# A change to a kernel

A Trainium2 kernel in raw Bass. Each change is traced through the code before it is run; then its result is given, and at the end why.

## The inputs

From the reference program:

~~~python
D_MODEL = 1024
BATCH = 1
SEQ = 128
DEPTH = 2
DEC_BATCH = 1
DEC_SEQ = 256
PAST_LEN = 128
GRID_W = 64
N_EVEN = (DEPTH + 1) // 2
N_ODD = DEPTH // 2
EPS = 1e-6
GLA_HEADS = 4
GLA_DK = 64
GLA_DV = 128
GLA_LOWRANK = 16
GLA_GATE_TEMP = 16.0
GLA_CHUNK = 64
ATT_HEADS = 8
ATT_KV_HEADS = 2
ATT_GROUP = ATT_HEADS // ATT_KV_HEADS
ATT_HD = 64
WINDOW = 128
ATT_BLOCK = 128
ROPE_BASE = 10000.0
ROPE_AXIS_DIMS = ATT_HD // 2
NEG = -1e30
IN_WIDTHS = (GLA_HEADS * GLA_DK, GLA_HEADS * GLA_DK, GLA_HEADS * GLA_DV, GLA_HEADS * GLA_DV,
             ATT_HEADS * ATT_HD, ATT_KV_HEADS * ATT_HD, ATT_KV_HEADS * ATT_HD, 2 * GLA_LOWRANK)
IN_WIDTH = sum(IN_WIDTHS)
IN_SPLITS = tuple(int(v) for v in np.cumsum(IN_WIDTHS)[:-1])
MIX_WIDTH = GLA_HEADS * GLA_DV + ATT_HEADS * ATT_HD
RWKV_HEAD = 64
RWKV_HEADS = D_MODEL // RWKV_HEAD
W_LORA = 64
A_LORA = 64
G_LORA = 128
RWKV_LN_EPS = 64e-5
N_GROUPS = 4
EXP_PER_GROUP = 4
N_EXPERTS = N_GROUPS * EXP_PER_GROUP
TOP_K = 2
~~~

The reference program's inputs, by name, type and shape:

~~~text
x_prompt: float32 [1, 128, 1024]
x_sample: float32 [1, 256, 1024]
c: float32 [1, 1024]
cache_attn_k: float32 [1, 1, 128, 2, 64]
cache_attn_v: float32 [1, 1, 128, 2, 64]
state_gla: float32 [1, 1, 2, 4, 64, 128]
state_rwkv: float32 [1, 1, 2, 16, 64, 64]
c_ctx: float32 [1024]
ada_w: float32 [2, 1024, 6144]
ada_b: float32 [2, 6144]
norm_mix: float32 [2, 1024]
norm_ffn: float32 [2, 1024]
norm_out: float32 [1024]
ev_w_in: float32 [1, 1024, 2336]
ev_w_out: float32 [1, 1024, 1024]
gla_dec_w: float32 [1, 2, 16, 256]
gla_dec_b: float32 [1, 2, 256]
gla_norm: float32 [1, 128]
att_sink: float32 [1, 8]
rw_mu: float32 [1, 6, 1024]
rw_wr: float32 [1, 1024, 1024]
rw_wk: float32 [1, 1024, 1024]
rw_wv: float32 [1, 1024, 1024]
rw_wo: float32 [1, 1024, 1024]
rw_w0: float32 [1, 2, 1024]
rw_w1: float32 [1, 2, 1024, 64]
rw_w2: float32 [1, 2, 64, 1024]
rw_a0: float32 [1, 2, 1024]
rw_a1: float32 [1, 2, 1024, 64]
rw_a2: float32 [1, 2, 64, 1024]
rw_g1: float32 [1, 1024, 128]
rw_g2: float32 [1, 128, 1024]
rw_kk: float32 [1, 1024]
rw_ka: float32 [1, 1024]
rw_rk: float32 [1, 16, 64]
rw_lnx_w: float32 [1, 1024]
rw_lnx_b: float32 [1, 1024]
moe_w_grp: float32 [2, 1024, 4]
moe_b_grp: float32 [2, 4]
moe_w_exp: float32 [2, 1024, 16]
moe_b_exp: float32 [2, 16]
moe_w_gate: float32 [2, 16, 1024, 512]
moe_w_up: float32 [2, 16, 1024, 512]
moe_w_down: float32 [2, 16, 512, 1024]
~~~

## The kernel

This version passes the check below. Parts that the changes do not touch are left out, as marked.

~~~python
from contextlib import ExitStack
import numpy as np
import concourse.bass as bass
from concourse import mybir
F32 = mybir.dt.float32
I32 = mybir.dt.int32
ALU = mybir.AluOpType
ACT = mybir.ActivationFunctionType
AX = mybir.AxisListType.X
P = 128
D = 1024
KC = D // P
CTX, LAT = 128, 256
T = CTX + LAT
STREAMS = ((0, 0, CTX), (1, CTX, T))
TILE = 2048
RING = 6
MC = 6 * KC
HD = 64
CH = 64
NCH = T // CH
GH, GV = 4, 128
AH, AKV = 8, 2
LR = 16
IN_W = 2336
NE, NG, EPG, FE = 16, 4, 4, 512
CAP = 96
SLOTS = 2 * T
EPS = 1e-6
LN_EPS = 64e-5
HALF_DECAY = float(np.exp(-0.5))
N_ADA = 2 * MC // 2
N_IN = 10
N_OUT = 4
N_MOE = NE * 6
AT_ADA = 0
AT_IN = AT_ADA + N_ADA
AT_OUT = AT_IN + N_IN
AT_MOE0 = AT_OUT + N_OUT
AT_RKV = AT_MOE0 + N_MOE
AT_LORA = AT_RKV + 12
AT_GATE = AT_LORA + 1
AT_WO = AT_GATE + 1
AT_MOE1 = AT_WO + 4
N_TILES = AT_MOE1 + N_MOE
V_COND = 0
V_ADA_B = V_COND + 2 * KC
V_NMIX = V_ADA_B + 2 * MC
V_NFFN = V_NMIX + 2 * KC
V_NOUT = V_NFFN + 2 * KC
V_MU = V_NOUT + KC
V_PAIR = V_MU + 6 * KC
PAIR_VECS = 9
V_GNORM = V_PAIR + PAIR_VECS * KC
V_DECB = V_GNORM + 1
V_N = V_DECB + 4
LEVELS = (1, 2, 4, 8, 16, 32)
C_ID = 0
C_ONES = C_ID + P
C_HEADS = C_ONES + P
C_INCL = C_HEADS + P
C_STRICT = C_INCL + 2 * CH
C_LEV = C_STRICT + 2 * CH
C_LEV1T = C_LEV + (len(LEVELS) - 1) * 2 * CH
C_BLOCK = C_LEV1T + 2 * CH
C_I32 = C_BLOCK + CH
C_I64 = C_I32 + 32
C_KEEP = C_I64 + CH
C_MASK = C_KEEP + T
C_COS = C_MASK + 2 * T
C_SIN = C_COS + LAT
C_PERM = C_SIN + LAT
C_TINY = C_PERM + HD
C_N = C_TINY + 1
# ... lines 75 to 82 left out
    def put(at, m):
        c[:64, at:at + CH] = m
        c[64:, at:at + CH] = m
# ... lines 86 to 121 left out
def router_constants():
    c = np.zeros((P, SLOTS + P), np.float32)
    c[:, :SLOTS] = np.arange(SLOTS)
    c[:, SLOTS:] = np.arange(P)[:, None] < np.arange(P)[None, :]
    return c
class Order:
    def __init__(self, eng, sem, past=None):
        self.eng, self.sem, self.past, self.n, self.at = eng, sem, past, 0, 0
    def __call__(self, ins):
        self.inc(ins)
        self.wait()
    def inc(self, ins):
        ins.then_inc(self.sem, 1)
        self.n += 1
    def wait(self):
        self.eng.wait_ge(self.sem, self.at + self.n)
        if self.past is not None:
            self.eng.sem_inc(self.past, 1)
    def enter(self, i, per):
        self.start, self.per = self.n, per
        self.at = i * per
    def leave(self, turns):
        assert self.n - self.start == self.per, self.n - self.start
        self.n = self.start + self.per * turns
        self.at = 0
def build(nc, xT, cst, rcst, vec, sinkr, ckT, cv, zgla, zrwkv, wrt, brt, dec2, wa2, wstream,
          yT, kT_out, vT_out, gla_out, rwkv_out):
    ctx = ExitStack()
    def sb(name, words):
        return ctx.enter_context(nc.sbuf_tensor(name, [P, words], F32))
    def sem(name):
        return ctx.enter_context(nc.semaphore(name))
    with ctx:
        ring = sb("ring", RING * TILE)
        XT_ = sb("XT", KC * T)
        HT_ = sb("HT", KC * T)
        C = sb("consts", C_N)
        V = sb("vecs", V_N)
        MOD = sb("mod", 2 * MC * 2)
        GAIN = sb("gain", 2 * 2 * KC * 2)
        SINK = sb("sink", AH)
        A = sb("arena", 30880)
        ps = ctx.enter_context(nc.psum_tensor("ps", [P, 8 * 512], F32))
        XT = XT_[:, :].rearrange("p (k t) -> p k t", k=KC)
        HT = HT_[:, :].rearrange("p (k t) -> p k t", k=KC)
# ... lines 167 to 171 left out
        def bank(b, cols=T, at=0):
            return ps[:, b * 512 + at:b * 512 + at + cols]
        def area(at, words, **dims):
            v = A[:, at:at + words]
            if not dims:
                return v
            names = " ".join(dims)
            return v.rearrange(f"p ({names}) -> p {names}", **dims)
# ... lines 180 to 203 left out
        def tile_in(pe, n, i=0):
            pe.wait_ge(w_in[n % RING], i * 16 + 16 * (n // RING + 1))
        def tile(n, **dims):
            names = " ".join(dims)
            return ring[:, n % RING * TILE:(n % RING + 1) * TILE].rearrange(f"p ({names}) -> p {names}", **dims)
        def linear(pe, at, chunks, rhs, ready, freed, rhs_wait=None, last_of=2, first=0):
            if rhs_wait is not None:
                pe.wait_ge(*rhs_wait)
            for m in chunks:
# ... lines 213 to 226 left out
        SC = area(0, 2 * KC, k=KC, c=2)
        ROWS = area(2 * KC, N_ADA * 256)
        with nc.Block() as block:
            @block.sync
            def _(sp):
                stream(sp, AT_IN + RING)
# ... lines 233 to 282 left out
        def norm_block(l, w, end, save=None):
            n = norms[0]
            norms[0] += 1
            RS, VAR = area(0, T), area(T, T)
            with nc.Block() as block:
                @block.sync
                def _(sp):
                    stream(sp, end)
# ... lines 291 to 312 left out
                def _(pe):
                    pe.wait_ge(s_sqs, n + 1)
                    pe.matmul(bank(0), ones, RS, start=True, stop=True).then_inc(s_ss, 1)
                @block.vector
                def _(dve):
                    for k in range(1, KC):
                        dve.wait_ge(s_sq, n * KC + k + 1)
                        dve_o(dve.tensor_tensor(RS, HT[:, 0, :] if k == 1 else RS, HT[:, k, :], ALU.add))
                    dve.sem_inc(s_sqs, 1)
                    dve.wait_ge(s_ss, n + 1)
                    dve.tensor_scalar(VAR, bank(0), 1.0 / D, EPS, ALU.mult, ALU.add).then_inc(s_var, 1)
                    dve.wait_ge(s_sd, n + 1)
                    dve_o(dve.reciprocal(RS, VAR))
                    for k in range(KC):
                        dve.tensor_tensor(HT[:, k, :], XT[:, k, :], RS, ALU.mult).then_inc(s_xn, 1)
        norm_block(0, 0, AT_IN + RING)
        a_ = [0]
        def take(words):
            a_[0] += words
            return a_[0] - words
        QG = area(take(2 * T), 2 * T, c=2, t=T)
        KG = area(take(2 * T), 2 * T, c=2, t=T)
        GVT = area(take(4 * T), 4 * T, h=4, t=T)
        SG = area(take(4 * T), 4 * T, h=4, t=T)
        at_aq = take(8 * T)
        AQK = area(at_aq, 8 * T, h=8, t=T)
        AK = area(take(2 * T), 2 * T, h=2, t=T)
        AVT = area(take(T), T)
        LRT = area(take(T), T)
        VR = area(take(T), T, a=3, d=P)
        GVR = area(take(2 * NCH * GV), 2 * NCH * GV, r=2, n=NCH, v=GV)
        LD = area(take(4 * T), 4 * T, r=2, d=2, t=T)
        CK = area(take(2 * P), 2 * P, h=2, t=P)
        CV = area(take(P), P, h=2, e=HD)
        DEC = area(take(4 * P), 4 * P)
        at_tmp = a_[0]
        OT = HT
# ... lines 350 to 352 left out
            def _(sp):
                sp.dma_start(CK[0:HD], ckT).then_inc(s_side, 16)
                sp.dma_start(CV, cv).then_inc(s_side, 16)
                sp.dma_start(DEC[0:2 * LR, :], dec2).then_inc(s_side, 16)
                stream(sp, AT_OUT + N_OUT)
                sp.wait_ge(s_side, 48)
            @block.tensor
            def _(pe):
                linear(pe, AT_IN, range(18), HT, s_in, s_in_ev)
                tile_in(pe, AT_IN + 9)
                pe.wait_ge(s_in_ev, 11)
                w = tile(AT_IN + 9, k=KC, c=256)
                for k in range(KC):
                    mm = pe.matmul(bank(2)[0:2 * LR, :], w[:, k, 0:2 * LR], HT[:, k, :], start=k == 0, stop=k == KC - 1)
                mm.then_inc(s_in, 1)
# ... lines 368 to 394 left out
        ROT = area(at_tmp, 10 * LAT, h=10, t=LAT)
        Z_ = area(at_tmp + 10 * LAT, 4 * T, r=2, d=2, t=T)
        E_ = area(at_tmp + 10 * LAT + 4 * T, 4 * T, r=2, d=2, t=T)
# ... lines 398 to 455 left out
            def _(pool):
                pass
# ... lines 458 to 475 left out
        NU = len(units)
        S = area(at_tmp, 3 * T, b=3, t=T)
        PR = area(at_tmp + 3 * T, 3 * T, b=3, t=T)
        PTR = area(at_tmp + 6 * T, 2 * T, b=2, t=T)
        ST = area(at_tmp + 8 * T, 8 * NU, u=NU, v=8)
# ... lines 481 to 484 left out
            def keys(b):
                return CTX if b < 0 else T
            @block.tensor
            def _(pe):
                def scores(u):
                    h, b = units[u]
                    kv = h // (AH // AKV)
                    if u >= 3:
                        pe.wait_ge(s_scr, u - 2)
                    if b < 0:
                        mm = pe.matmul(bank(u % 3, CTX), AQK[0:HD, h, 0:CTX], AK[0:HD, kv, 0:CTX], start=True, stop=True)
                    else:
                        q = AQK[0:HD, h, CTX + P * b:CTX + P * b + P]
                        pe.matmul(bank(u % 3, P), q, CK[0:HD, kv, :], start=True, stop=True)
                        mm = pe.matmul(bank(u % 3, LAT, P), q, AK[0:HD, kv, CTX:T], start=True, stop=True)
                    mm.then_inc(s_sc, 1)
                def turn(u):
                    pe.wait_ge(s_pn, u + 1)
                    if u >= 2:
                        pe.wait_ge(s_ptc, u - 1)
                    for a in range(keys(units[u][1]) // P):
                        mm = pe.transpose(bank(3 + u % 2, P, P * a), PR[:, u % 3, P * a:P * a + P], ident)
                    mm.then_inc(s_pt, 1)
                def mix(u):
                    h, b = units[u]
                    kv = h // (AH // AKV)
                    pe.wait_ge(s_ptc, u + 1)
                    if u >= 2:
                        pe.wait_ge(s_aoc, u - 1)
                    vs = [VR[:, 0, HD * kv:HD * kv + HD]] if b < 0 else \
                        [CV[:, kv, :], VR[:, 1, HD * kv:HD * kv + HD], VR[:, 2, HD * kv:HD * kv + HD]]
                    o = bank(5 + u % 2, P)[HD * (h % 2):HD * (h % 2) + HD]
                    for a, v in enumerate(vs):
                        mm = pe.matmul(o, v, PTR[:, u % 2, P * a:P * a + P], start=a == 0, stop=a == len(vs) - 1)
                    mm.then_inc(s_ao, 1)
# ... lines 520 to 529 left out
                def exps(u):
                    h, b = units[u]
                    n = keys(b)
                    act.wait_ge(s_nm, u + 1)
                    if u >= 3:
                        act.wait_ge(s_pt, u - 2)
                    act.activation(ST[:, u, 3:4], SINK[:, h:h + 1], ACT.Exp, bias=ST[:, u, 1:2])
                    act.activation(PR[:, u % 3, 0:n], S[:, u % 3, 0:n], ACT.Exp, bias=ST[:, u, 1:2],
                                   accum_out=ST[:, u, 2:3]).then_inc(s_p, 1)
                def store_turned(u):
                    n = keys(units[u][1])
                    act.wait_ge(s_pt, u + 1)
                    if u >= 2:
                        act.wait_ge(s_ao, u - 1)
                    act.activation(PTR[:, u % 2, 0:n], bank(3 + u % 2, n), ACT.Copy).then_inc(s_ptc, 1)
                def store_out(u):
                    h, b = units[u]
                    act.wait_ge(s_ao, u + 1)
                    p0, t0 = HD * (h % 2), 0 if b < 0 else CTX + P * b
                    act.activation(OT[p0:p0 + HD, 4 + h // 2, t0:t0 + P], bank(5 + u % 2, P)[p0:p0 + HD],
                                   ACT.Copy).then_inc(s_aoc, 1)
# ... lines 551 to 574 left out
                def back(u):
                    n = keys(units[u][1])
                    dve.wait_ge(s_p, u + 1)
                    dve_o(dve.tensor_tensor(ST[:, u, 4:5], ST[:, u, 2:3], ST[:, u, 3:4], ALU.add))
                    dve_o(dve.reciprocal(ST[:, u, 5:6], ST[:, u, 4:5]))
                    dve.tensor_scalar(PR[:, u % 3, 0:n], PR[:, u % 3, 0:n], ST[:, u, 5:6], None,
                                      ALU.mult).then_inc(s_pn, 1)
# ... lines 582 to 587 left out
        B = area(take(4 * T), 4 * T, r=2, d=2, t=T)
# ... lines 589 to 591 left out
        KN = area(take(4 * T), 4 * T, r=2, d=2, t=T)
        KD = area(take(4 * T), 4 * T, r=2, d=2, t=T)
        KDR = area(take(4 * T), 4 * T, r=2, d=2, n=NCH, k=HD)
        QA = [area(at, 4 * T, r=2, d=2, n=NCH, i=CH) for at in (at_qa0, take(4 * T))]
        TOT = area(take(4 * NCH), 4 * NCH, r=2, d=2, n=NCH)
        EBT = area(take(4 * NCH), 4 * NCH, r=2, d=2, n=NCH)
        ZVG = area(take(4 * 2 * NCH * GV), 4 * 2 * NCH * GV, g=2, r=2, x=2 * NCH, v=GV)
        ZFG = area(take(4 * GV), 4 * GV, r=2, d=2, v=GV)
        OF = area(take(8 * T), 8 * T, d=2, h=4, t=T)
        assert a_[0] <= 30880
        LANES = ((0, (2, 3, 4, 5)), (1, (5, 4, 3, 2)), (0, (0, 1)), (1, (1, 0)))
        def lanes_at(s):
            return [(a, d, n[s]) for a, (d, n) in enumerate(LANES) if s < len(n)]
        FIRST = (0, 4, 8, 10)
# ... lines 606 to 613 left out
        with nc.Block() as block:
            def flat(v):
                return v.rearrange("p r d t -> p (r d t)")
            @block.sync
            def _(sp):
                for r in range(2):
                    for g, h in enumerate(halves):
                        sp.dma_start(ZVG[h, g, r, 0:2], zgla[r][h]).then_inc(s_zin, 16)
                sp.wait_ge(s_zin, 64)
            @block.gpsimd
            def _(pool):
                for s in range(4):
                    for a, d, n in lanes_at(s):
                        for g in range(2):
                            h = halves[1 - g]
                            pool_g(pool.tensor_copy(ZVG[h, g, :, FIRST[s] + a], GVR[h, :, n]))
            @block.vector
            def _(dve):
# ... lines 632 to 669 left out
                for r in range(2):
                    dve.wait_ge(s_am, r + 1)
                    m = C[:, C_INCL:C_INCL + 2 * CH].rearrange("p (d i) -> p d i", d=2).unsqueeze(2)
                    for g in range(2):
                        h = halves[1 - g]
                        last = dve.tensor_tensor(
                            QA[g][h, r], ps[h, 1024 * r:1024 * r + 2 * T].rearrange("p (d n i) -> p d n i", d=2, n=NCH),
                            m[h].broadcast_to([HD, 2, NCH, CH]), ALU.mult)
                    last.then_inc(s_ams, 1)
                    dve.tensor_copy(KDR[:, r], ps[:, 2048 + 1024 * r:2048 + 1024 * r + 2 * T].rearrange(
# ... lines 680 to 716 left out
            def _(pe):
                pe.wait_ge(s_qk, 1)
                for r in range(2):
                    for which in range(2):
                        for d in range(2):
                            for n in range(NCH):
                                for hp in range(2):
                                    h = slice(HD * hp, HD * hp + HD)
                                    i = slice(CH * n, CH * n + CH)
                                    c = 1024 * r + 2048 * which + T * d + CH * n
                                    o = ps[halves[1 - hp], c:c + CH]
# ... lines 728 to 775 left out
            def _(act):
                act.wait_ge(s_go2, 1)
                act.activation(SQ4, O4, ACT.Square).then_inc(s_gsq, 1)
                act.wait_ge(s_gv, 1)
                act.activation(SQ4, SQ4, ACT.Sqrt).then_inc(s_gsd, 1)
            @block.tensor
            def _(pe):
                pe.wait_ge(s_gsq, 1)
                for h in range(4):
                    mm = pe.matmul(bank(h), ones, SQ4[:, T * h:T * h + T], start=True, stop=True)
                mm.then_inc(s_gss, 1)
# ... lines 787 to 790 left out
                def _(sp):
                    stream(sp, end)
                @block.tensor
                def _(pe):
                    linear(pe, at, range(8), src, s_o, s_oc)
                @block.vector
                def _(dve):
                    for m in range(KC):
                        dve.wait_ge(s_o, m + 1)
                        if m % 2 == 1:
                            dve.sem_inc(w_used, 1)
                        for c, a, b in STREAMS:
                            last = dve.scalar_tensor_tensor(out=XT[:, m, a:b], in0=bank(m)[:, a:b],
                                                            scalar=mod[:, l, 2, m, c:c + 1], in1=XT[:, m, a:b],
                                                            op0=ALU.mult, op1=ALU.add)
                        last.then_inc(s_oc, 1)
        out_block(0, AT_OUT, OT, AT_OUT + N_OUT + RING, "mixer0_out")
        def moe_block(l, at, end):
            tag = f"moe{l}_"
            m0 = 2 * T
            ACC = area(m0, KC * T, k=KC, t=T)
            r0 = m0 + KC * T
            WR = area(r0, KC * 20, k=KC, e=20)
            BR = area(r0 + 160, 20)
            LG = area(r0 + 180, 60, a=3, e=20)
            RW = area(r0 + 240, 3 * 64, a=3, e=64)
            MK = area(r0 + 432, 3 * NE, a=3, e=NE)
            SLOT = area(r0 + 480, 3 * NE, a=3, e=NE)
            CNT = area(r0 + 531, 1)
            CNTI = A[:, r0 + 532:r0 + 533].bitcast(I32)
            OFF = area(r0 + 533, NE)
            OFFI = A[:, r0 + 549:r0 + 549 + NE].bitcast(I32)
            ONE = area(r0 + 565, 3 * NE, a=3, e=NE)
            S12 = area(r0 + 613, 6, x=2, a=3)
            RC = area(r0 + 619, SLOTS + P)
            b0 = r0 + 619 + SLOTS + P
            IOTA, BEFORE = RC[:, 0:SLOTS], RC[:, SLOTS:SLOTS + P]
# ... lines 828 to 831 left out
            GATES = RW[:, :, 0:16]
            with nc.Block() as block:
                @block.sync
                def _(sp):
                    sp.dma_start(WR, wrt[l]).then_inc(s_rw, 16)
                    sp.dma_start(BR, brt[l].partition_broadcast(P)).then_inc(s_rw, 16)
                    sp.dma_start(RC, rcst).then_inc(s_rw, 16)
                    sp.wait_ge(s_rw, 48)
# ... lines 840 to 855 left out
                def _(act):
                    act.wait_ge(s_m, 1)
                    for a in range(3):
                        act_o.inc(act.activation(RW[:, a, 44:48], LG[:, a, 0:4], ACT.Exp, bias=RW[:, a, 40:41],
                                                 accum_out=RW[:, a, 48:49]))
                        act_o.inc(act.activation(RW[:, a, 49:50], RW[:, a, 38:39], ACT.Exp, bias=RW[:, a, 39:40]))
                    act_o.wait()
                    act.sem_inc(s_ex, 1)
                @block.vector
                def _(dve):
# ... lines 866 to 868 left out
                    dve_o(dve.tensor_tensor(LG, bank(0, 60).rearrange("p (a e) -> p a e", a=3),
                                            BR.unsqueeze(1).broadcast_to([P, 3, 20]), ALU.add))
                    def first_max(x, one, mx, t):
                        dve_o(dve.tensor_reduce(mx, x, AX, ALU.max))
                        dve_o(dve.tensor_tensor(one, x, mx.broadcast_to([P, 3, 4]), ALU.is_equal))
                        dve_o(dve.tensor_scalar(t, one[:, :, 0:1], -1.0, 1.0, ALU.mult, ALU.add))
                        for j in range(1, 4):
                            dve_o(dve.tensor_tensor(one[:, :, j:j + 1], one[:, :, j:j + 1], t, ALU.mult))
                            if j < 3:
                                dve_o(dve.tensor_tensor(t, t, one[:, :, j:j + 1], ALU.subtract))
                    G = RW[:, :, 16:20]
                    first_max(LG[:, :, 0:4], G, RW[:, :, 50:51], RW[:, :, 51:52])
                    sel = RW[:, :, 20:24]
                    by_group = GATES.rearrange("p a (g j) -> p a g j", g=NG)
                    gb = G.unsqueeze(3).broadcast_to([P, 3, NG, EPG])
                    dve_o(dve.tensor_tensor(by_group, LG[:, :, 4:20].rearrange("p a (g j) -> p a g j", g=NG), gb, ALU.mult))
                    dve_o(dve.tensor_reduce(sel, GATES.rearrange("p a (g j) -> p a j g", g=NG), AX, ALU.add))
                    F1, F2 = RW[:, :, 24:28], RW[:, :, 28:32]
                    first_max(sel, F1, RW[:, :, 52:53], RW[:, :, 51:52])
                    sel2 = RW[:, :, 32:36]
                    dve_o(dve.tensor_scalar(sel2, F1, -3.0e38, None, ALU.mult))
                    dve_o(dve.tensor_tensor(sel2, sel2, sel, ALU.add))
                    first_max(sel2, F2, RW[:, :, 38:39], RW[:, :, 51:52])
                    dve_o(dve.tensor_scalar(RW[:, :, 39:40], RW[:, :, 52:53], -1.0, None, ALU.mult))
                    dve_o(dve.tensor_scalar(RW[:, :, 40:41], RW[:, :, 50:51], -1.0, None, ALU.mult))
                    dve.sem_inc(s_m, 1)
                    dve_o(dve.tensor_tensor(sel2, F1, F2, ALU.add))
                    mk4 = MK.rearrange("p a (g j) -> p a g j", g=NG)
                    dve_o(dve.tensor_tensor(mk4, gb, sel2.unsqueeze(2).broadcast_to([P, 3, NG, EPG]), ALU.mult))
                    dve.sem_inc(s_mk, 1)
                    chosen = (RW[:, :, 56:60], RW[:, :, 60:64])
# ... lines 900 to 902 left out
                    x1, den = RW[:, :, 49:50], RW[:, :, 53:54]
                    dve_o(dve.tensor_scalar(den, x1, 1.0, None, ALU.add))
                    dve_o(dve.tensor_tensor(den, den, RW[:, :, 48:49], ALU.mult))
                    dve_o(dve.reciprocal(RW[:, :, 54:55], den))
                    dve_o(dve.tensor_tensor(RW[:, :, 55:56], RW[:, :, 54:55], x1, ALU.mult))
                    dve_o(dve.tensor_tensor(F1, F1, RW[:, :, 54:55].broadcast_to([P, 3, 4]), ALU.mult))
                    dve_o(dve.tensor_tensor(F2, F2, RW[:, :, 55:56].broadcast_to([P, 3, 4]), ALU.mult))
                    dve_o(dve.tensor_tensor(F1, F1, F2, ALU.add))
                    dve_o(dve.tensor_tensor(by_group, gb, F1.unsqueeze(2).broadcast_to([P, 3, NG, EPG]), ALU.mult))
                    dve.wait_ge(s_rk, 1)
                    totals = bank(1, NE, NE * 3)
                    dve_o(dve.tensor_reduce(CNT, totals, AX, ALU.max))
                    dve_o(dve.tensor_copy(CNTI, CNT))
                    dve_o(dve.tensor_tensor_scan(OFF, C[:, C_ONES:C_ONES + NE], totals, 0.0, ALU.mult, ALU.add))
                    dve_o(dve.tensor_tensor(OFF, OFF, totals, ALU.subtract))
                    dve_o.inc(dve.tensor_copy(OFFI, OFF))
                    dve_o(dve.tensor_tensor(SLOT, bank(1, 3 * NE).rearrange("p (a e) -> p a e", a=3),
                                            OFF.unsqueeze(1).broadcast_to([P, 3, NE]), ALU.add))
                    for x, kept in enumerate(chosen):
                        one4 = ONE.rearrange("p a (g j) -> p a g j", g=NG)
                        dve_o(dve.tensor_tensor(one4, gb, kept.unsqueeze(2).broadcast_to([P, 3, NG, EPG]), ALU.mult))
                        dve_o(dve.tensor_tensor(ONE, ONE, SLOT, ALU.mult))
                        dve_o(dve.tensor_reduce(S12[:, x, :].unsqueeze(2), ONE, AX, ALU.add))
            TOK = area(b0, KC * (SLOTS + CAP), k=KC, s=SLOTS + CAP)
            o1 = b0 + KC * (SLOTS + CAP)
            OUTT = area(o1, KC * (SLOTS + CAP), k=KC, s=SLOTS + CAP)
            o2 = o1 + KC * (SLOTS + CAP)
            HR = area(o2, 3 * D, a=3, d=D)
            SEL = area(o2 + 3 * D, 3 * SLOTS, a=3, s=SLOTS)
            SELG = area(o2 + 3 * D + 3 * SLOTS, 3 * SLOTS, a=3, s=SLOTS)
            NST = SLOTS // P
            OUTR = area(o2, NST * D, s=NST, d=D)
            o3 = o2 + 3 * D + 6 * SLOTS
            SGT = area(o3, NST * T, s=NST, t=T)
            HIDG = area(o3 + NST * T, 4 * CAP, f=4, s=CAP)
            SLG = area(o3 + NST * T + 4 * CAP, 2 * CAP, b=2, s=CAP)
            assert o3 + NST * T + 6 * CAP <= 30880 and NST * D <= 3 * D + 6 * SLOTS
            GB = area(b0, NE * T, e=NE, t=T)
            HID = area(b0 + NE * T, 4 * T, f=4, t=T)
            SL = area(b0 + (NE + 4) * T, 2 * T, b=2, t=T)
            GT = area(b0 + (NE + 6) * T, T)
# ... lines 944 to 946 left out
            with nc.Block() as block:
                @block.sync
                def _(sp):
                    stream(sp, end)
# ... lines 951 to 1040 left out
                def gathered_dve(dve):
                    order = Order(dve, s_ord)
                    for a in range(3):
                        order.inc(dve.tensor_scalar(SEL[:, a, :], IOTA, S12[:, 0, a:a + 1], None, ALU.is_equal))
                    order.wait()
                    for a in range(3):
# ... lines 1047 to 1050 left out
                    GTMP = OUTT[:, 0:3, 0:SLOTS]
# ... lines 1052 to 1082 left out
                def general_pe(pe):
# ... lines 1084 to 1087 left out
                    for e in range(NE):
                        if e >= 4:
                            pe.wait_ge(s_hg, e - 3)
                        pe.matmul(bank(4 + e % 4), ident[0:NE, e:e + 1].broadcast_to([NE, P]), GT[0:NE, :],
                                  start=True, stop=True).then_inc(s_ga, 1)
                    pe.wait_ge(s_hg, NE)
# ... lines 1094 to 1122 left out
                def general_act(act):
                    act.wait_ge(s_tr, 1)
                    act.activation(GT[0:NE, :], bank(1)[0:NE], ACT.Copy).then_inc(s_sgt, 1)
                    for e in range(NE):
                        act.wait_ge(s_ga, e + 1)
                        act.activation(GB[:, e, :], bank(4 + e % 4), ACT.Copy).then_inc(s_hg, 1)
                    with act.Fori(0, NE) as e:
                        for f in range(4):
                            act.wait_ge(s_gu, e * 4 + (f + 1))
                            act.wait_ge(s_hid, e * 4 + (f + 1))
                            act.activation(SL[:, f % 2, :], bank(2 * (f % 2)), ACT.Silu).then_inc(s_silu, 1)
# ... lines 1134 to 1158 left out
                def by_load(eng, gathered, general):
                    most = eng.value_load(CNTI[0:1, 0:1])
                    with eng.If(most < CAP + 1):
                        gathered(eng)
                    with eng.Else():
                        general(eng)
                @block.tensor
                def _(pe):
                    by_load(pe, gathered_pe, general_pe)
                @block.scalar
                def _(act):
                    by_load(act, gathered_act, general_act)
                @block.vector
                def _(dve):
                    by_load(dve, gathered_dve, general_dve)
# ... lines 1174 to 1177 left out
        XX = area(take(KC * T), KC * T, k=KC, t=T)
        XM = [area(take(KC * T), KC * T, k=KC, t=T) for _ in range(2)]
        RT, KT, VT, GG = (area(take(KC * T), KC * T, k=KC, t=T) for _ in range(4))
        LH = area(take(2 * T), 2 * T, d=2, t=T)
        WA2 = area(take(2 * D), 2 * D, d=2, k=KC, c=P)
        GHID = area(take(T), T)
        at_top = a_[0]
        assert at_top <= 30880
        WO_EARLY = 2
        s_xx, s_xm, s_pj, s_pjc, s_wa = (sem("shift_ready"), sem("mixed_input_ready"), sem("rwkv_product_ready"),
                                         sem("rwkv_product_stored"), sem("second_factors_in"))
        with nc.Block() as block:
            MIX = (0, 2, 3, 1, 4, 5)
            @block.sync
            def _(sp):
                sp.dma_start(WA2, wa2).then_inc(s_wa, 16)
                stream(sp, AT_WO + WO_EARLY)
                sp.wait_ge(s_wa, 16)
            @block.vector
            def _(dve):
# ... lines 1198 to 1202 left out
                dve_o(dve.scalar_tensor_tensor(out=XX.rearrange("p k t -> p (k t)"), in0=XX.rearrange("p k t -> p (k t)"),
                                               scalar=0.5, in1=HT_[:, :], op0=ALU.mult, op1=ALU.subtract))
                done = (0, 0, 8, 16, 24, 26)
                for x, mu in enumerate(MIX):
# ... lines 1207 to 1262 left out
        LDF, BF, BCF, KCF, KKAF, KDF, ATF, PF = (area(take(U2), U2) for _ in range(8))
        AR = area(take(2 * U2), 2 * U2, d=2, n=NCH, x=2, i=CH)
        BEB = area(take(2 * U2), 2 * U2, d=2, n=NCH, g=2, i=CH)
        assert a_[0] <= low
        a_[0] = at_top
        AB, BK = (area(take(2 * U2), 2 * U2, g=2, d=2, n=NCH, i=CH) for _ in range(2))
        RKV = area(take(3 * T), 3 * T, x=3, t=T)
        PV = area(take(PAIR_VECS), PAIR_VECS)
        LNV = area(take(2), 2)
        W2C = area(take(2 * P), 2 * P, d=2, c=P)
        KK = area(take(T), T)
        TW = area(take(2 * NCH), 2 * NCH, d=2, n=NCH)
        EW = area(take(2 * NCH), 2 * NCH, d=2, n=NCH)
        EWC = area(take(2 * NCH), 2 * NCH)
        ZF = area(take(2 * HD), 2 * HD, d=2, v=HD)
        BON = GHID
# ... lines 1279 to 1282 left out
        def spare_ring(words):
            b_[0] += words
            assert b_[0] <= (spare + RING - WO_EARLY) * TILE <= RING * TILE
            return ring[:, b_[0] - words:b_[0]]
        AF, DTF, SF, M1F = (spare_ring(U2) for _ in range(4))
        KAB = spare_ring(2 * U2).rearrange("p (d n g i) -> p d n g i", d=2, n=NCH, g=2)
        DF = AF
        DC, DTC = (SF[:, x * T:x * T + T].rearrange("p (d n j) -> p d n j", d=2, j=32) for x in range(2))
        RM = spare_ring(2 * U2).rearrange("p (g d n i) -> p g d n i", g=2, d=2, i=CH)
        RH = spare_ring(4 * HD).rearrange("p (a v) -> p a v", a=4)
        ZV = spare_ring(2 * U2).rearrange("p (g x v) -> p g x v", g=2, v=HD)
        def dt(v):
            return v.rearrange("p (d t) -> p d t", d=2)
        def dn(v):
            return v.rearrange("p (d n i) -> p d n i", d=2, n=NCH)
        OD = dt(PF)
        KK2 = KCF[:, 0:T]
        NLEV = len(LEVELS) - 1
        (s_ic, s_si, s_lo, s_sg, s_ldr, s_cum, s_ksq, s_kss, s_kr, s_krr, s_cu, s_ex2, s_op, s_ma, s_ms, s_bon, s_rt, s_rst, s_cc, s_inv,
         s_ll, s_ls, s_lr, s_rh, s_rhs, s_so, s_sos, s_st, s_out, s_os, s_zu, s_osum, s_mean, s_osq, s_var2, s_vs, s_or, s_rstd, s_ln, s_pd,
         s_po) = (
            sem("rw_" + name) for name in (
                "pair_inputs_copied", "pair_state_in", "lora_products_ready", "lora_sigmoids_ready",
                "log_decay_scaled", "log_decay_summed", "kk_squares_ready",
                "kk_square_sums_ready", "kk_root_ready", "kk_scale_ready", "cumulated_ready", "decay_exps_ready",
                "operands_ready", "matrices_ready", "matrices_stored", "bonus_stored", "rows_ready", "rows_stored",
                "operands_kept", "inverse_level_ready", "level_left_ready", "level_left_stored", "level_right_ready",
                "rhs_ready", "rhs_stored", "solved_ready", "solved_stored", "step_state_products_ready", "step_out_ready", "step_out_stored",
                "state_updated", "out_sum_ready", "out_mean_ready", "out_squares_ready", "out_square_sums_ready",
                "out_variance_ready", "out_root_ready", "out_scale_ready", "norm_vectors_kept", "pair_done", "pair_state_out"))
        s_past = sem("rw_products_past_a_wait")
        pool_o = Order(nc.gpsimd, s_pool, sem("rw_pool_past_a_wait"))
        POOL_PER, DVE_PER = 27, 38
        NMA, NMS, NINV, NLL = 3, 5, 2 * (NLEV + 1), 2 * NLEV
        def chunk_products(b):
            return ps[:, 512 * b:512 * b + 2 * U2].rearrange("p (d n x i) -> p d n x i", d=2, n=NCH, x=2)
        LEFT_BANKS, RIGHT_BANKS = (3, 0), (1, 2)
        def msk(at):
            return C[:, at:at + 2 * CH].rearrange("p (d i) -> p d i", d=2).unsqueeze(2).broadcast_to([P, 2, NCH, CH])
        def msk1(at, d):
            return C[:, at + d * CH:at + d * CH + CH].unsqueeze(1).broadcast_to([P, NCH, CH])
        def each_pair(eng, core, prep):
            prep(eng, 0)
            with eng.Fori(0, KC - 1) as c:
                core(eng, c, prep)
            core(eng, KC - 1, None)
        halves = (slice(0, HD), slice(HD, P))
        with nc.Block() as block:
            @block.sync
            def _(sp):
                sp.sem_inc(s_po, 16)
                with sp.Fori(0, KC) as c:
                    sp.wait_ge(s_pd, c + 1)
                    for g, h in enumerate(halves):
                        sp.dma_start(ZV[h, g, 0:2], zrwkv[bass.ds(c, 1)].rearrange("r p d v -> (r p) d v")[h]
                                     ).then_inc(s_si, 16)
                    sp.wait_ge(s_zu, c * 3 + 2)
                    sp.dma_start(rwkv_out[bass.ds(c, 1)].rearrange("r p d v -> (r p) d v"), ZF).then_inc(s_po, 16)
                sp.wait_ge(s_po, 16 * KC + 16)
            def prep_act(act, j):
                for x, src in enumerate((RT, KT, VT)):
                    act.activation(RKV[:, x, :], src[:, bass.ds(j, 1), :].rearrange("p a t -> p (a t)"), ACT.Copy)
                act.activation(W2C, WA2[:, :, bass.ds(j, 1), :].rearrange("p d a c -> p d (a c)"), ACT.Copy)
                act.activation(PV, V[:, bass.ds(j * PAIR_VECS + V_PAIR, PAIR_VECS)], ACT.Copy).then_inc(s_ic, 1)
            def prep_act_rest(act, j):
                act.wait_ge(s_ic, j + 1)
                act.wait_ge(s_lo, j + 1)
                for d in range(2):
                    act.activation(dt(LDF)[:, d], bank(4 + d), ACT.Sigmoid, bias=PV[:, d:d + 1])
                    last = act.activation(dt(KKAF)[:, d], bank(6 + d), ACT.Sigmoid, bias=PV[:, 2 + d:3 + d])
                last.then_inc(s_sg, 1)
                act.wait_ge(s_kss, j + 1)
                act.activation(KK2, bank(4), ACT.Sqrt, bias=C[:, C_TINY:C_TINY + 1]).then_inc(s_kr, 1)
                act.wait_ge(s_cu, j + 1)
                act.activation(EW, TW, ACT.Exp)
                al, rho = (AR[:, :, :, x, :] for x in range(2))
                act.activation(al, al, ACT.Exp)
                act.activation(rho, dn(BF), ACT.Exp)
                act.activation(LDF, BF, ACT.Exp, scale=-1.0)
                act.activation(BCF, BCF, ACT.Exp).then_inc(s_ex2, 1)
            def prep_act_all(act, j):
                prep_act(act, j)
                prep_act_rest(act, j)
            def prep_pool(pool, j):
                r_, k_ = RKV[:, 0, :], RKV[:, 1, :]
                b, ld = dt(BF), dt(LDF)
                kb, kkb = (v.unsqueeze(1).broadcast_to([P, 2, T]) for v in (k_, KK))
                kkc, rc = (v.rearrange("p (n i) -> p n i", i=CH).unsqueeze(1).broadcast_to([P, 2, NCH, CH])
                           for v in (KK, r_))
                al, rho = (AR[:, :, :, x, :] for x in range(2))
                pool.wait_ge(s_ic, j + 1)
                pool.sem_inc(pool_o.past, 1)
                pool_o(pool.tensor_scalar(KK, k_, PV[:, 4:5], None, ALU.mult))
                pool_o(pool.tensor_tensor(KK2, KK, KK, ALU.mult))
                pool.sem_inc(s_ksq, 1)
                pool.wait_ge(s_sg, j + 1)
                pool.sem_inc(pool_o.past, 1)
                pool_o(pool.tensor_scalar(LDF, LDF, -HALF_DECAY, None, ALU.mult))
                pool.sem_inc(s_ldr, 1)
                pool_o(pool.tensor_scalar(KDF, KKAF, -1.0, PV[:, 5:6], ALU.add, ALU.mult))
                pool_o(pool.tensor_scalar(KDF, KDF, 1.0, None, ALU.add))
                pool_o.inc(pool.tensor_tensor(dt(KDF), dt(KDF), kb, ALU.mult))
                pool.wait_ge(s_cum, j + 1)
                pool.sem_inc(pool_o.past, 1)
                pool_o(pool.tensor_copy(TW, dn(BF)[:, :, :, CH - 1]))
                pool_o(pool.tensor_tensor(b[:, 1], ld[:, 1], b[:, 1], ALU.subtract))
                pool_o(pool.tensor_tensor(dn(BF)[:, 1], dn(BF)[:, 1],
                                          TW[:, 1].unsqueeze(2).broadcast_to([P, NCH, CH]), ALU.add))
                pool.wait_ge(s_cc, j + 1)
                pool_o.inc(pool.tensor_tensor(al, dn(BF), dn(LDF), ALU.subtract))
                pool_o.inc(pool.tensor_tensor(BCF.rearrange("p (n i) -> p n i", i=CH),
                                              TW.rearrange("p d n -> p (d n)").unsqueeze(2).broadcast_to([P, 2 * NCH, CH]),
                                              BF.rearrange("p (n i) -> p n i", i=CH), ALU.subtract))
                pool_o.wait()
                pool.sem_inc(s_cu, 1)
                pool.wait_ge(s_ex2, j + 1)
                pool_o(pool.tensor_tensor(rho, rho, rc, ALU.mult))
                for g, h in enumerate(halves):
                    pool_o(pool.tensor_tensor(KAB[h, :, :, 1 - g, :], dn(KDF)[h], dn(LDF)[h], ALU.mult))
                pool.wait_ge(s_krr, j + 1)
                pool_o(pool.tensor_tensor(KK, KK, KK2, ALU.mult))
                pool_o.inc(pool.tensor_tensor(dt(KKAF), dt(KKAF), kkb, ALU.mult))
                pool_o.inc(pool.tensor_tensor(al, al, kkc, ALU.mult))
                pool_o.wait()
                for g, h in enumerate(halves):
                    pool_o(pool.tensor_tensor(BEB[h, :, :, g, :], dn(KKAF)[h], dn(LDF)[h], ALU.mult))
                pool_o.inc(pool.tensor_tensor(KCF, KDF, BCF, ALU.mult))
                pool_o.wait()
                pool_o.inc(pool.tensor_tensor(BCF, KKAF, BCF, ALU.mult))
                pool_o(pool.tensor_tensor(KK, dt(KDF)[:, 0], dt(KDF)[:, 1], ALU.add))
                pool_o(pool.tensor_scalar(KK, KK, 0.5, PV[:, 6:7], ALU.mult, ALU.mult))
                pool_o(pool.tensor_tensor(KK, KK, r_, ALU.mult))
                pool.sem_inc(s_op, 1)
            def prep_dve(dve, j):
                dve.wait_ge(s_ldr, j + 1)
                for d in range(2):
                    last = dve.tensor_tensor_scan(dt(BF)[:, d], C[:, C_KEEP:C_KEEP + T], dt(LDF)[:, d], 0.0,
                                                  ALU.mult, ALU.add)
                last.then_inc(s_cum, 1)
            def prep_dve_root(dve, j):
                dve.wait_ge(s_kr, j + 1)
                dve.reciprocal(KK2, KK2).then_inc(s_krr, 1)
            def wait(pe, s, value):
                pe.wait_ge(s, value)
                pe.sem_inc(s_past, 1)
            def prep_pe_lora(pe, j):
                wait(pe, s_ic, j + 1)
                for d in range(2):
                    for g in range(2):
                        mm = pe.matmul(bank(4 + 2 * g + d), W2C[halves[g], d], LH[halves[g], d], start=True, stop=True)
                mm.then_inc(s_lo, 1)
            def prep_pe_norm(pe, j):
                wait(pe, s_ksq, j + 1)
                wait(pe, s_sg, j + 1)
                pe.matmul(bank(4), heads, KK2, start=True, stop=True).then_inc(s_kss, 1)
            def prep_pe(pe, j):
                prep_pe_lora(pe, j)
                prep_pe_norm(pe, j)
# ... lines 1441 to 1467 left out
            def core_dve(dve, c, prep):
                v_ = RKV[:, 2, :]
                for g, h in enumerate(halves):
                    dve_o.inc(dve.memset(ZV[h, g, 2:4], 0.0))
                block32 = C[:, C_BLOCK:C_BLOCK + CH].unsqueeze(1).broadcast_to([P, NCH, CH])
                i32 = C[:, C_I32:C_I32 + 32].unsqueeze(1).broadcast_to([P, NCH, 32])
                def split(v):
                    return v.rearrange("p n (b j) -> p n b j", b=2)
                def twice(v):
                    return v.unsqueeze(2).broadcast_to([P, NCH, 2, 32])
                for d in range(2):
                    if d:
                        dve.tensor_tensor(dn(M1F), chunk_products(0)[:, :, :, 1, :], msk(C_INCL), ALU.mult
                                          ).then_inc(s_ms, 1)
                    dve.wait_ge(s_ma, c * NMA + 1)
                    a_t = chunk_products(0)[:, d, :, 0, :]
                    dve_o.inc(dve.tensor_tensor(dn(DTF)[:, d], a_t, msk1(C_LEV1T, d), ALU.mult))
                    dve_o(dve.tensor_tensor(dn(ATF)[:, d], a_t, msk1(C_STRICT, d), ALU.mult))
                    dve.sem_inc(s_ms, 1)
                    dve_o.inc(dve.tensor_tensor(DTC[:, d], dn(DTF)[:, d, :, 0:32], dn(DTF)[:, d, :, 32:64], ALU.add))
                    dve_o(dve.tensor_tensor(dn(AF)[:, d], dn(ATF)[:, d], block32, ALU.mult))
                    dve_o(dve.tensor_tensor(DTC[:, d], i32, DTC[:, d], ALU.subtract))
                    dve.transpose(DC[:, d].rearrange("p n j -> p (n j)"),
                                  DTC[:, d].rearrange("p n j -> p (n j)")).then_inc(s_inv, 1)
                for n in range(1, NLEV + 1):
# ... lines 1493 to 1497 left out
                    for d in range(2):
                        dve.wait_ge(s_ll, c * NLL + (2 * n - 1 + d))
                        mask = msk1(C_LEV + 2 * (n - 1) * CH, d)
                        if n < NLEV:
                            p_ = bank(LEFT_BANKS[d], NCH * 32).rearrange("p (n j) -> p n j", j=32)
                            dve.tensor_tensor(split(dn(PF)[:, d]), twice(p_), split(mask), ALU.mult).then_inc(s_ls, 1)
                        else:
                            dve.tensor_tensor(dn(PF)[:, d], bank(LEFT_BANKS[d]).rearrange("p (n i) -> p n i", i=CH), mask, ALU.mult).then_inc(s_ls, 1)
                    if n == 1:
                        dve.wait_ge(s_ma, c * NMA + 2)
# ... lines 1508 to 1512 left out
                    for d in range(2):
                        dve.wait_ge(s_lr, c * NLL + (2 * n - 1 + d))
                        if n == NLEV:
                            dve.tensor_tensor(dt(DTF)[:, d], dt(DTF)[:, d], bank(RIGHT_BANKS[d]),
                                              ALU.subtract).then_inc(s_inv, 1)
                            continue
                        dtc, dc = (v[:, d].rearrange("p n j -> p (n j)") for v in (DTC, DC))
                        dve_o(dve.tensor_tensor(dtc, dtc, bank(RIGHT_BANKS[d], NCH * 32), ALU.subtract))
                        last = dve.transpose(dc, dtc)
                        if n == NLEV - 1:
                            dve_o(last)
                            dve.tensor_tensor(split(dn(DF)[:, d]), twice(DC[:, d]), split(block32), ALU.mult)
                            last = dve.tensor_tensor(split(dn(DTF)[:, d]), twice(DTC[:, d]), split(block32), ALU.mult)
                        last.then_inc(s_inv, 1)
                    if n == 4 and prep:
# ... lines 1528 to 1530 left out
                for s in range(4):
# ... lines 1532 to 1534 left out
                    def lanes(b, h):
                        return bank(b, w * HD)[h].rearrange("p (a v) -> p a v", v=HD)
# ... lines 1537 to 1543 left out
                    dve.wait_ge(s_rh, c * 4 + (s + 1))
                    dve.tensor_copy(RH[:, 0:w], lanes(0, slice(0, P))).then_inc(s_rhs, 1)
                    if s == 1:
                        dve.wait_ge(s_po, c * 16 + 16)
                    for h, g, a, b, new in to:
                        last = dve.tensor_tensor(new, ZV[h, g, x + a:x + b],
                                                 EWC[h, x + a:x + b].unsqueeze(2).broadcast_to([HD, b - a, HD]), ALU.mult)
                    if to:
                        dve_o(last)
                    dve.wait_ge(s_so, c * 4 + (s + 1))
                    for g, h in enumerate(halves):
                        last = dve.tensor_scalar(ZV[h, g, x:x + w], lanes(1, h), -1.0, None, ALU.mult)
                    last.then_inc(s_sos, 1)
                    if to:
# ... lines 1558 to 1581 left out
            def out_pool(pool, c):
                pool.wait_ge(s_rstd, c + 1)
                pool_o(pool.tensor_tensor(OD[:, 0], OD[:, 0], OD[:, 1], ALU.mult))
                pool_o(pool.tensor_scalar(OD[:, 0], OD[:, 0], LNV[:, 0:1], LNV[:, 1:2], ALU.mult, ALU.add))
                pool_o(pool.tensor_tensor(OD[:, 0], OD[:, 0], BON, ALU.add))
                pool.tensor_tensor(OT[:, bass.ds(c, 1), :].rearrange("p a t -> p (a t)"), OD[:, 0],
                                   GG[:, bass.ds(c, 1), :].rearrange("p a t -> p (a t)"), ALU.mult).then_inc(s_pd, 1)
            def core_pe(pe, c, prep):
                chunks = [(d, n) for d in range(2) for n in range(NCH)]
                by_d = (chunks[:NCH], chunks[NCH:])
                def each(banks, left, right, some, wide=CH):
                    for d, n in some:
                        for h in halves:
                            mm = pe.matmul(bank(banks[d], wide, wide * n)[h], left(h, d, n), right(h, d, n),
                                           start=True, stop=True)
                    return mm
                def mat(v):
                    return lambda h, d, n: dn(v)[h, d, n]
                def turned(v, order, bk):
                    for x, n in enumerate(order):
                        mm = pe.transpose(ps[0:HD, 512 * bk + P * x:512 * bk + P * x + P], v[:, CH * n:CH * n + CH], ident)
                    mm.then_inc(s_rt, 1)
# ... lines 1604 to 1647 left out
                if not prep:
                    pe.wait_ge(s_rst, c * 3 + 3)
                    pe.wait_ge(s_bon, c + 1)
                dT, m1 = dn(DTF), dn(M1F)
                for s in range(4):
                    ln = [(g, h, FIRST[s] + a, a, d, n) for g, h in enumerate(halves) for a, d, n in lanes_at(s)]
# ... lines 1654 to 1681 left out
            def _(act):
                each_pair(act, core_act, prep_act_all)
            @block.gpsimd
            def _(pool):
                pool.sem_inc(s_pd, 1)
                pool_o.inc(pool.memset(BEB, 0.0))
                pool_o(pool.memset(KAB, 0.0))
                prep_pool(pool, 0)
                with pool.Fori(0, KC - 1) as c:
                    pool_o.enter(c, POOL_PER)
                    prep_pool(pool, c + 1)
                    out_pool(pool, c)
                    pool_o.leave(KC - 1)
                out_pool(pool, KC - 1)
            @block.vector
            def _(dve):
                dve.sem_inc(s_vs, 1)
                dve.sem_inc(s_cc, 1)
                prep_dve(dve, 0)
                prep_dve_root(dve, 0)
                with dve.Fori(0, KC - 1) as c:
                    dve_o.enter(c, DVE_PER)
                    core_dve(dve, c, prep_dve)
                    dve_o.leave(KC - 1)
                core_dve(dve, KC - 1, None)
            @block.tensor
            def _(pe):
                each_pair(pe, core_pe, prep_pe)
        out_block(1, AT_WO, OT, AT_MOE1 + RING, "mixer1_out")
        norm_block(1, 1, AT_MOE1 + RING)
        moe_block(1, AT_MOE1, N_TILES)
        norm_block(None, 0, N_TILES)
_INS = ["xT", "cst", "rcst", "vec", "sinkr", "ckT", "cv", "zgla", "zrwkv", "wrt", "brt", "dec2", "wa2", "wstream"]
_OUTS = [("yT", (P, KC * T)), ("kT_out", (HD, 2, CTX)), ("vT_out", (P, CTX)), ("gla_out", (2, P, 2, GV)),
         ("rwkv_out", (KC, P, 2, HD))]
def cols(v):
    return np.asarray(v, np.float32).reshape(-1, P).T
def tiles_of(w, width=256):
    k, n = w.shape
    return w.reshape(k // P, P, n // width, width).transpose(2, 1, 0, 3).reshape(n // width, P, -1)
# ... lines 1722 to 1778 left out
def kernel(**inputs):
# ... lines 1780 to 1783 left out
    args = [nc.dram_tensor(n, arrays[n].shape, F32, kind="ExternalInput").ap() for n in _INS]
    args += [nc.dram_tensor(n, shape, F32, kind="ExternalOutput").ap() for n, shape in _OUTS]
# ... lines 1786 to 1795 left out
~~~

## The check

Each version is built for the chip and then run in the instruction-level simulator with its race detector on. The run must end, and the outputs must be finite and agree with the reference within bounds. A version can fail by a data race, a semaphore race, a deadlock, NaN or inf, wrong values, a read of memory that it has not written, or a refusal by the build. The simulator fills memory that was never written with NaN and refuses most reads of bytes that still belong to an earlier tile.

## Change 1, to the kernel above

~~~diff
--- before.py
+++ after.py
@@ -1416,7 +1416,7 @@
             def prep_dve(dve, j):
                 dve.wait_ge(s_ldr, j + 1)
                 for d in range(2):
-                    last = dve.tensor_tensor_scan(dt(BF)[:, d], C[:, C_KEEP:C_KEEP + T], dt(LDF)[:, d], 0.0,
+                    last = dve.tensor_tensor_scan(dt(BF)[:, d][:, ::-1], C[:, C_KEEP:C_KEEP + T], dt(LDF)[:, d][:, ::-1], 0.0,
                                                   ALU.mult, ALU.add)
                 last.then_inc(s_cum, 1)
             def prep_dve_root(dve, j):
~~~

### Trace

1. The single hunk is in `prep_dve`. In `tensor_tensor_scan`, the output `dt(BF)[:, d]` becomes `dt(BF)[:, d][:, ::-1]`, and the input `dt(LDF)[:, d]` becomes `dt(LDF)[:, d][:, ::-1]`, for d = 0 and d = 1. The middle operand `C[:, C_KEEP:C_KEEP + T]` keeps its forward order. The buffers are BF (`take(U2)`), LDF and the constants, all in SBUF. Semaphores `s_ldr` and `s_cum` keep their lines.

2. Ordering first. `dve.wait_ge(s_ldr, j + 1)` stands before both scans. Pool increments `s_ldr` after `pool_o(pool.tensor_scalar(LDF, LDF, -HALF_DECAY, None, ALU.mult))`, and `pool_o` waits for that instruction to complete. For j = 0 the value is 1 and for j = 7 it is 8. `last.then_inc(s_cum, 1)` sits on the d = 1 scan, and Pool reads BF after `pool.wait_ge(s_cum, j + 1)`. The reversed view covers the same 384 words per direction, so the byte set is unchanged. No new race and no unmet wait follow from the hunk.

3. Is the operand legal? `dt(BF)[:, d]` is [128, 384] with step 1. The reversed view starts at element 383 and steps by -1, so it stays within the same row. Dim 0 still steps one partition. The Trainium skill's VectorE pages name a unit step of +1 or -1 in the access conditions, so a backward inner step is a form the engine knows. The input and output do not alias, since LDF and BF are separate takes. Whether the builder's slicing accepts `::-1` is decided by no printed line, so nothing is held against it. Element count stays at 384 on all three operands.

4. What did the scan compute? The op is state = keep * state + ld, starting from 0.0. The lines that fill C_KEEP are left out. The consumer fixes its meaning: `pool.tensor_copy(TW, dn(BF)[:, :, :, CH - 1])` takes element 63 of each chunk as the chunk's total, which needs a prefix sum reset at scan positions 0, 64, ..., 320. On those positions keep is 0.

5. What does it compute now? Scan position i handles token 383 - i. Position 0 is token 383, position 63 is token 320, position 64 is token 319. The resets at multiples of 64 therefore fall on tokens 383, 319, 255, 191, 127 and 63, the last token of each chunk. Chunk boundaries still line up, so nothing leaks across chunks, and BF[t] is now the suffix sum of ld from t to the chunk's end, for both d.

6. Does a later line expect a suffix for one direction? For d = 1 Pool runs `b[:, 1] = ld[:, 1] - b[:, 1]` and then adds `TW[:, 1]`. With a prefix b this gives total - prefix + ld, the inclusive suffix sum; so d = 1 was already reversed by these two lines. For d = 0 no line converts: the prefix is used as is. Thus both directions depended on a prefix.

7. Follow a chunk with ld = -0.1 at each token. Before: BF[0] = -0.1, BF[63] = -6.4, TW = -6.4. After: BF[0] = -6.4, BF[63] = -0.1, and TW = -0.1. For d = 0, rho = exp(BF) at token 0 is exp(-6.4) instead of exp(-0.1), and `BCF` = TW - BF is +6.3 at token 0 where it was -6.3. For d = 1, token 0 becomes -0.1 + 6.4 - 0.1 = +6.2 where it was -6.4. Decays turn into growth.

8. Does anything downstream cancel this? `al = BF - LDF`, `act.activation(LDF, BF, ACT.Exp, scale=-1.0)`, `act.activation(rho, dn(BF), ACT.Exp)` and `act.activation(EW, TW, ACT.Exp)` all use the changed values directly. EW carries the state decay across chunks; `EWC`, which multiplies ZV, has its write left out. The diff alters no other line. The values reach `rwkv_out` through ZF, and yT through OD, GG and `out_block(1, ...)`.

9. Could the growth reach inf? ld lies between -0.6065 and 0, since it is -HALF_DECAY times a sigmoid, so a chunk's sum is above -38.9 and exp is below about 8e16. Each exponential is finite in fp32, whose limit is near exp(88). Products between tokens of a chunk telescope to the same order. State growth over four chunks, or squares in the output norm, could overflow only if decays sit near their maximum, which no printed line establishes.

10. Every read byte is still written, ordering is intact, and no bank or slot changes. The certain fault is the wrong cumulative decay and wrong chunk total in both directions, for all eight pairs. Overflow is possible but needs extreme data. The forecast is finite outputs that disagree with the reference.

Verdict before the run: it gives wrong values (chance of passing: 3 in 100).

### Result

The version produced NaN or inf.

~~~text
NonfiniteError: arena has 3615 nonfinite elements, 7.354736328125%
~~~

## Trying a fix

Steps 6 to 8 found this fault, and step 9 allowed its overflow. The arena's 3615 nonfinite elements are 7.354736328125% of 49152, one [128, 384] view; growth compounding over chunks likely made them. Pool must take each total at token 0 and convert direction 0, not direction 1.

~~~diff
--- before.py
+++ after.py
@@ -1385,8 +1385,8 @@
                 pool.wait_ge(s_cum, j + 1)
                 pool.sem_inc(pool_o.past, 1)
-                pool_o(pool.tensor_copy(TW, dn(BF)[:, :, :, CH - 1]))
-                pool_o(pool.tensor_tensor(b[:, 1], ld[:, 1], b[:, 1], ALU.subtract))
-                pool_o(pool.tensor_tensor(dn(BF)[:, 1], dn(BF)[:, 1],
-                                          TW[:, 1].unsqueeze(2).broadcast_to([P, NCH, CH]), ALU.add))
+                pool_o(pool.tensor_copy(TW, dn(BF)[:, :, :, 0]))
+                pool_o(pool.tensor_tensor(b[:, 0], ld[:, 0], b[:, 0], ALU.subtract))
+                pool_o(pool.tensor_tensor(dn(BF)[:, 0], dn(BF)[:, 0],
+                                          TW[:, 0].unsqueeze(2).broadcast_to([P, NCH, CH]), ALU.add))
                 pool.wait_ge(s_cc, j + 1)
                 pool_o.inc(pool.tensor_tensor(al, dn(BF), dn(LDF), ALU.subtract))
~~~

The reversed scans stay. Direction 1 already holds its suffix sum, and direction 0 becomes total minus suffix plus ld, its inclusive prefix. TW again holds whole-chunk totals, so the decays stay at or below one apart from rounding. Three ordered Pool instructions remain, so POOL_PER holds at 27. Direction 0 now carries the subtraction's rounding, as direction 1 did before. The remaining risk is a left-out reader of BF or of the old order. Chance of passing: 92 in 100.

The patched version passed the check.

The run confirms that the reversed scans can stay once Pool takes the totals at token 0 and converts direction 0; the patched version was not run on a chip. The patch cures the fault and gives up nothing of the change, with `POOL_PER` still 27. That growth "compounding over chunks likely made" the nonfinite values is a guess resting partly on left-out lines; the run does not locate the first overflow. The message's percentage fixes a count of 49152 elements; that they form one [128, 384] view is inferred.

## Why change 1 failed

The rule is that a scan's direction, the token at which its total is read, and the direction that Pool converts must agree. `prep_pool` sets the last two. Before the change, both forward scans left a prefix, with the total at `CH - 1` and direction 1 converted, so every kept decay difference was at most 0. The code decides it: a chip would compute the same wrong growth; the simulator merely reports it.

The trace in hindsight. Steps 4 to 8 found the fault correctly. Step 9 was too sure in treating overflow as needing decays near their maximum, and step 10 repeated it as "extreme data".

Step 9's telescoping holds only in part. `al` is built from `BF - LDF`, while the other factor is exp of minus `BF`, so each token between the two ends of a product leaves one extra minus ld. With decays that is harmless; with growth it adds to the exponent, and the inverse levels sum many such products.

Step 9 named the squares in the output norm but gave them no number: 8e16 squared is already about 6e33, before the extra terms, sums over channels and the data's own factors. That made inf a serious rival of finite wrong values. The actual decays are not printed, so the first overflow was not derivable.

To carry over. When a change flips the sign of exponents in a decay recurrence, carry the largest factor through the masked matrix solve, the state and any squaring against the fp32 limit before choosing wrong values over inf.
